# A change to a kernel

A Trainium2 kernel in raw Bass. Each change is traced through the code before it is run; then its result is given, and at the end why.

## The inputs

From the reference program:

~~~python
D_MODEL = 1024
BATCH = 1
SEQ = 512
DEPTH = 2
N_A = max(1, DEPTH // 2)
N_B = DEPTH - N_A
HGRN_HEADS = 8
HGRN_DK = D_MODEL // HGRN_HEADS
HGRN_DV = D_MODEL // HGRN_HEADS
HGRN_FDIM = HGRN_HEADS * HGRN_DK
HGRN_CHUNK = 16
SB_HEADS = 8
SB_HEAD_DIM = 128
SB_DIM = SB_HEADS * SB_HEAD_DIM
SB_QBLOCK = 128
PEER_HEADS = 4
PEER_NKEYS = 128
PEER_N = PEER_NKEYS * PEER_NKEYS
PEER_DK = 256
PEER_TOPK = 16
PEER_TOKEN_BLOCK = 128
NORM_EPS = 1e-6
DEPTH_2 = 1
CONV_CH = 512
CONV_WIDTH = 31
N_HEADS = 8
N_KV_HEADS = 2
HEAD_DIM = 64
WINDOW = 128
ATTN_BLOCK = 128
N_GROUPS = 4
EXPERTS_PER_GROUP = 8
N_EXPERTS = N_GROUPS * EXPERTS_PER_GROUP
EXPERT_TOP_K = 2
D_FF_EXPERT = 512
MOE_BLOCK = 128
Q_DIM = N_HEADS * HEAD_DIM
KV_DIM = N_KV_HEADS * HEAD_DIM
IN_COLS = 2 * CONV_CH + Q_DIM + 2 * KV_DIM + 2 * D_MODEL
_drawn_inputs = setup_inputs
def setup_inputs(seed=0):
    out = dict(first_inputs(seed))
    for name, value in second_inputs(seed + 1).items():
        if name != "x":
            out[name + "_2"] = value
    return out
def setup_inputs(seed=0):
    import zlib
    import numpy as np
    out = dict(_drawn_inputs(seed))
    spreads = {}
    factors = {'norm_mix_g': 3.157,
     'norm_ffn_g': 3.292,
     'hgrn_onorm_g': 2.845,
     'kv_ada_b': 3.149,
     'kv_norm_g': 3.787,
     'ln_conv_g_2': 2.969,
     'ln_conv_b_2': 3.198,
     'sinks_2': 3.951,
     'b_expert_2': 9.667,
     'b_group_2': 3.629}
    for name, (base, spread) in spreads.items():
        noise = np.random.default_rng([zlib.crc32(name.encode()), seed]).standard_normal(out[name].shape)
        drawn = base * np.exp(spread * noise) if base else spread * noise
        out[name] = __import__('jax').numpy.asarray(drawn.astype(out[name].dtype))
    for name, factor in factors.items():
        out[name] = (out[name] * factor).astype(out[name].dtype)
    return out
~~~

## The kernel

This version passes the check below. Parts that the changes do not touch are left out, as marked.

~~~python
import concourse.bass as bass
from concourse import mybir
from contextlib import ExitStack
F32 = mybir.dt.float32
I32 = mybir.dt.int32
U32 = mybir.dt.uint32
ALU = mybir.AluOpType
ACT = mybir.ActivationFunctionType
AXIS_X = mybir.AxisListType.X
P = 128
D = 1024
SEQ = 512
# ... lines 13 to 24 left out
def build_program(nc, A, out):
    ctx = ExitStack()
    with ctx:
        sems = {}
        def sem(name):
            if name not in sems:
                sems[name] = ctx.enter_context(nc.semaphore(name))
            return sems[name]
# ... lines 33 to 43 left out
        psum = ctx.enter_context(nc.psum_tensor("psum", [P, 8, 512], F32))
        def mem(name, off, *dims, parts=(0, P), dt=None):
            pat, step = [], 1
            for d in reversed(dims):
                if isinstance(d, tuple):
                    pat.append([d[0], d[1]])
                    step = d[0] * d[1]
                else:
                    pat.append([step, d])
                    step *= d
            ap = bass.AP(arena, parts[0] * WORDS + layout[name] + off, [[WORDS, parts[1]]] + pat[::-1])
            return ap if dt is None else ap.bitcast(dt)
        def bank(b, off=0, *dims, parts=(0, P)):
            pat, step = [], 1
            for d in reversed(dims or (512,)):
                if isinstance(d, tuple):
                    pat.append([d[0], d[1]])
                    step = d[0] * d[1]
                else:
                    pat.append([step, d])
                    step *= d
            return bass.AP(psum, parts[0] * 4096 + b * 512 + off, [[4096, parts[1]]] + pat[::-1])
# ... lines 66 to 82 left out
        ada, kva, win = A["ada_w"], A["kv_ada_w"], A["hgrn_w_in"]
        KEYS0 = A["peer_subkeys"][0].rearrange("h p n d -> n (h p) d")
        for hf in range(2):
            add(f"hgrn_in{hf}", [w_rows(win[0], D * part, c) for part in (1, 0, 2, 3) for c in range(2)])
            columns = (lambda ap, n0, c: w_cols(ap, n0 + 512 * c)) if hf == 0 else w_rows
            add(f"hgrn_out{hf}", [columns(A["hgrn_w_out"][0], 0, c) for c in range(2)])
            queries = (f"peer_q0{hf}", [columns(A["peer_w_q"][0], 0, c) for c in range(2)])
# ... lines 90 to 94 left out
        for hf in range(2):
            add(f"kv{hf}", [w_rows(A["kv_w"], D * part, c) for part in range(2) for c in range(2)])
            add(f"sb_q{hf}", [w_rows(A["sb_w_q"][0], 0, c) for c in range(2)])
            add(f"sb_out{hf}", [w_rows(A["sb_w_out"][0], 0, c) for c in range(2)])
            add(f"peer_q1{hf}", [w_rows(A["peer_w_q"][1], 0, c) for c in range(2)])
            add(f"keys{hf}", [A["peer_subkeys"][1].rearrange("h p n d -> n (h p) d")])
        w2 = A["w_in_2"][0]
        for hf in range(2):
            add(f"in2{hf}", [w_cols(w2, 512), w_cols(w2, 0), w_cols(w2, 1024), w_cols(w2, 1536, 256)]
                + [w_cols(w2, 1792 + 512 * c) for c in range(4)])
            add(f"attn_out{hf}", [A["w_attn_out_2"][0].rearrange("(a j p) n -> a p j n", a=2, p=64)])
            add(f"conv_out{hf}", [A["w_conv_out_2"][0].rearrange("(k p) n -> p k n", p=P)])
            add(f"out2{hf}", [w_cols(A["w_out_2"][0], 512 * c) for c in range(2)])
# ... lines 108 to 111 left out
        def load_weights(sp):
            for i in range(len(stream)):
# ... lines 114 to 117 left out
                if i == marks["peer_q00"]:
                    sp.wait_ge(sem("a_pe"), a_pe(0, "dl11"))
                    sp.dma_start(QUERY_W, w_cols(A["peer_w_q"][0], 0)).then_inc(sem("query_w"), 16)
# ... lines 121 to 123 left out
        def load_weight(eng, i):
            src, dst = stream[i], wslot(i)
            if i in (marks["attn_out0"], marks["attn_out1"]):
                dst = dst.rearrange("p k n -> p (k n)").rearrange("p (j n) -> p j n", n=D)
                for a in range(2):
                    eng.dma_start(dst[64 * a:64 * a + 64], src[a]).then_inc(w_ready(i), 16)
# ... lines 130 to 138 left out
            eng.dma_start(dst, src).then_inc(w_ready(i), 16)
# ... lines 140 to 158 left out
        def enter(eng, n):
            if n:
                for e in ENG:
                    eng.wait_ge(sem(f"left_{e}"), n)
        def leave(eng, who):
            eng.drain().then_inc(sem(f"left_{who}"), 1)
        chained = {"dve": 0, "act": 0, "pool": 0}
        def linker(eng, who):
            def link(ins):
                chained[who] += 1
                ins.then_inc(sem(f"chain_{who}"), 1)
                eng.wait_ge(sem(f"chain_{who}"), chained[who])
# ... lines 171 to 175 left out
        H = lambda t, n0=0, n=D: mem("h", t * D + n0, n)
# ... lines 177 to 184 left out
        def setup_sp(sp):
            for at, n, row in ((48, 8, A["c"][0]), (64, 16, A["ada_b"][0, 0:2 * D]), (80, 8, A["norm_mix_g"][0]),
                               (56, 8, A["hgrn_lb_logits"][0]), (88, 8, A["hgrn_lb_logits"][1])):
# ... lines 188 to 190 left out
        def setup_pool(pool):
# ... lines 192 to 199 left out
            pool.iota(mem("iota", 0, 64), pattern=[[1, 64]], base=0, channel_multiplier=0,
                      allow_small_or_imprecise_dtypes=True)
            pool.memset(MASK(0, P), 1)
            pool.memset(MASK(1, 3 * P), 0)
            pool.memset(FIRST_OF_32, 0.0)
            link(pool.memset(mem("cols", COL_EPS + 1, 1), 1.0))
            pool.wait_ge(sem("ident"), 1)
            nf = mem("c_rep", 256, SEQ // CHUNK, CHUNK)
            pool.affine_select(out=nf, in_=nf, compare_op=ALU.not_equal, fill=0.0, base=0,
                               pattern=[[0, SEQ // CHUNK], [1, CHUNK]], channel_multiplier=0)
            pool.affine_select(out=mem("negtri", 0, P), in_=mem("negones", 0, P), compare_op=ALU.is_ge, fill=0.0,
                               base=0, pattern=[[-1, P]], channel_multiplier=1)
            pool.affine_select(out=mem("before", 0, P), in_=ones, compare_op=ALU.is_gt, fill=0.0,
                               base=0, pattern=[[1, P]], channel_multiplier=-1)
            cc = MASK(0, CPT, CHUNK)
            link(pool.affine_select(out=cc, in_=cc, compare_op=ALU.is_ge, fill=0.0, base=0,
                                    pattern=[[-CHUNK, CPT], [0, CHUNK]], channel_multiplier=1))
            link(pool.affine_select(out=cc, in_=cc, compare_op=ALU.is_ge, fill=0.0, base=0,
                                    pattern=[[CHUNK, CPT], [1, CHUNK]], channel_multiplier=-1))
            for q in range(GR):
                link(pool.tensor_copy(mem("cols", 72, 32, parts=(32 * q, 32)), mem("ident", 32 * q, 32, parts=(32 * q, 32))))
            link(pool.memset(NEGMASK, 0.0))
            link(pool.affine_select(out=NEGMASK, in_=NEGMASK, compare_op=ALU.is_gt, fill=NEG, base=0,
                                    pattern=[[1, P]], channel_multiplier=-1))
            for lv in range(1, LEVELS):
                w = CHUNK << (lv - 1)
                n = P // (2 * w)
                view = mem("not_first", lv * P + w, (2 * w, n), w, dt=I32)
                link(pool.memset(view, 1))
                link(pool.affine_select(out=view, in_=view, compare_op=ALU.is_ge, fill=0.0, base=0,
                                        pattern=[[-2 * w, n], [0, w]], channel_multiplier=1))
                link(pool.affine_select(out=view, in_=view, compare_op=ALU.is_ge, fill=0.0, base=w - 1,
                                        pattern=[[2 * w, n], [0, w]], channel_multiplier=-1))
# ... lines 233 to 250 stand in the diff
            act.activation(mem("cols", COL_LB, 8), mem("cols", COL_L0, 8), ACT.Sigmoid).then_inc(sem("lb"), 1)
            act.wait_ge(sem("consts"), 1)
        def setup_dve(dve):
            dve.wait_ge(sem("turned_columns"), 1)
            dve.tensor_copy(mem("tiny", 0, 104), bank(0, 0, 104)).then_inc(sem("columns"), 1)
            dve.wait_ge(sem("columns"), 1)
            dve.tensor_tensor(mem("cols", COL_L0, 8), mem("tiny", 56, 8), mem("tiny", 88, 8), ALU.subtract)\
               .then_inc(sem("lb"), 1)
            dve.wait_ge(sem("c_silu"), 1)
            dve.tensor_copy(mem("tiny", 128, KD, 32), mem("tiny", 104, (1, KD), (0, 32))).then_inc(sem("c_silu"), 1)
            dve.wait_ge(sem("lb"), 2)
            dve.tensor_scalar(mem("cols", COL_OMLB, 8), mem("cols", COL_LB, 8), -1.0, 1.0, ALU.mult, ALU.add)
            dve.wait_ge(sem("consts"), 1)
        def setup_pe(pe):
            pe.wait_ge(sem("ident"), 1)
            pe.wait_ge(sem("staged"), 160)
            pe.transpose(bank(0, 0, 104), STAGED(0, 104), mem("ident", 0, 104, parts=(0, 104))).then_inc(sem("turned_columns"), 1)
            pe.wait_ge(sem("c_silu"), 2)
            pe.wait_ge(sem("consts"), 1)
        def last_norm_act(act):
            for t in range(TT):
                act.wait_ge(sem("combined"), 2 * (t + 1))
                act.activation(mem("t", 2 * D, D), H(t), ACT.Square,
                               accum_out=mem("cols", COL_SS + t, 1)).then_inc(sem("norm_sq"), 1)
                act.wait_ge(sem("norm_sq"), t + 1)
                act.activation(mem("cols", COL_RMS + t, 1), mem("cols", COL_SS + t, 1), ACT.Sqrt, scale=1.0 / D,
                               bias=col(COL_EPS)).then_inc(sem("norm_rms"), 1)
        Q2 = 2 * PH
        NS = NSEL // GR
        PAIR = 2
        NR = 6
        TILES = 2 * TT
        RING = lambda n, k: mem(("r2", "r4", "r3")[n % NR // 2], (n % 2 * PAIR + k) * D, D)
# ... lines 284 to 300 left out
        def ring_filled(eng, n):
            eng.wait_ge(sem(f"ring{n % NR}"), 16 * PAIR * (n // NR + 1))
# ... lines 303 to 316 left out
        def route_dve(dve, t, link):
# ... lines 318 to 323 left out
                dve.wait_ge(sem("a_act"), a_act(t >= 2, "sc3" if t else "sc1"))
# ... lines 325 to 328 left out
            for half in range(2):
                for g in range(4 * half, 4 * half + 4):
# ... lines 331 to 384 left out
        U_TAB, V_TAB = (A[n].rearrange("l n d -> (l n) d") for n in ("peer_u", "peer_v"))
# ... lines 386 to 474 left out
        def sum_pe(pe, t, s):
# ... lines 476 to 482 left out
            for half in range(2):
                for g in range(GR):
                    last = pe.matmul(bank(ACC + half, 0, 512, parts=(32 * g, 32)),
                                     lhsT=mem("t", D + (s // 4 % 2) * 512 + (g * GR + s % 4) * 32, 32),
                                     rhs=RING(pairs[g // PAIR], g % PAIR)[:, half * 512:(half + 1) * 512],
                                     start=s == 0, stop=s == NS - 1, skip_group_check=True)
            last.then_inc(sem("v_used"), 1)
        def finish_dve(dve, t, link):
# ... lines 491 to 494 left out
            dve.tensor_tensor(H(t % TT), H(t % TT), bank(ACC, 0, D), ALU.add).then_inc(sem("acc_used"), 1)
# ... lines 496 to 510 left out
        def mod_source(j):
# ... lines 512 to 515 left out
            return w_cols(ada[l], 1024 * at + 512 * h), A["ada_b"][l:l + 1, 1024 * at + 512 * h:1024 * at + 512 * h + 512]
# ... lines 517 to 524 left out
        def mod_load(eng, j):
            eng.dma_start(MOD_W(j), mod_source(j)[0]).then_inc(sem(f"mod_w{j % 2}" if j >= FIRST_CHUNKS else f"mod_first{j}"), 16)
        def mod_arrived(eng, j):
            if j >= FIRST_CHUNKS:
                eng.wait_ge(sem(f"mod_w{j % 2}"), 16 * ((j - FIRST_CHUNKS) // 2 + 1))
            else:
                eng.wait_ge(sem(f"mod_first{j}"), 16)
# ... lines 532 to 554 left out
        def mod_stored(eng, j):
            eng.wait_ge(sem(f"mod_stored{j % 4}"), 16 * sum(i <= j and i % 4 == j % 4 for i in ROW_NO))
        def mods_stored(eng):
            for j in sorted(ROW_NO)[-4:]:
                mod_stored(eng, j)
# ... lines 560 to 640 left out
        LEAD_PE = (scan_pe_names(0) + ["ss00", "ss01"] + scan_pe_names(1) + ["o0", "ss10", "ss11", "o2", "o1",
                   "turn_2_0", "turn_2_1", "o3", "pq0", "pq1", "sc0", "sc1", "turn_2_2", "turn_2_3", "pq2", "pq3", "sc2", "sc3"])
# ... lines 643 to 659 left out
        a_pe, a_act, a_dve = by_half(A_PE), by_half(A_ACT), by_half(A_DVE)
        A_LAST_USE = [["f_", "f3", "q_", "q3", "v_", "v3", "g_", "g3"] + tail
                      for tail in (["o1", "o3", "pq3"], ["o_", "o3", "pq_", "pq3", "kt1"])]
# ... lines 663 to 669 left out
            c, w = i // 2, row_half(first + i // 2)
            if i % 2 == 0:
                w_arrived(pe, first + c)
            for b in (i % 2 * 2, i % 2 * 2 + 1):
                for m in (2 * b, 2 * b + 1):
                    for k in range(4):
                        last = pe.matmul(bank(b, (m % 2) * 256, 256), lhsT=w[:, k, m * P:(m + 1) * P], rhs=rhs(4 * c + k),
                                         start=c == 0 and m % 2 == 0 and k == 0, stop=c == 1 and k == 3, skip_group_check=True)
                if c:
                    did(last)
            if i == 1:
                did(last)
        def by_token_pe(pe, first, i, lhs, did):
            c, w = i // 2, row_half(first + i // 2)
            if i % 2 == 0:
                w_arrived(pe, first + c)
            for b in (i % 2 * 2, i % 2 * 2 + 1):
                for k in range(4):
                    last = pe.matmul(bank(b), lhsT=lhs(4 * c + k, (b % 2) * P, P), rhs=w[:, k, (b // 2) * 512:(b // 2) * 512 + 512],
                                     start=c == 0 and k == 0, stop=c == 1 and k == 3, skip_group_check=True)
                if c:
                    did(last)
            if i == 1:
                did(last)
        def pairs_late():
            for i in range(4):
                yield (2 * i - 4, 2 * i - 3) if i >= 2 else ()
        def first_pe(pe, hf):
            on_act = lambda name: pe.wait_ge(sem("a_act"), a_act(hf, name))
            on_dve = lambda name: pe.wait_ge(sem("a_dve"), a_dve(hf, name))
            did = lambda ins: ins.then_inc(sem("a_pe"), 1)
            head = lambda n, h, o=0, w=256: ab(n, hf, h * 256 + o, w)
            on_dve("raw1")
            pe.wait_ge(sem("a_act"), a_act(0, "sc3" if hf else "skt1"))
# ... lines 704 to 711 stand in the diff
                if i < 2:
                    on_act(f"f{2 * i + 1}")
                project_pe(pe, first + 2, i, lambda k: head("X", k), did)
                yield
            for i in range(4):
                if i < 2:
                    on_act(f"q{2 * i + 1}")
                by_token_pe(pe, first + 4, i, lambda k, o, n: head("X", k, o, n), did)
                yield
            for i in range(4):
                if i < 2:
                    on_dve(f"v{2 * i + 1}")
                project_pe(pe, first + 6, i, lambda k: head("X", k), did)
                yield
            for lv in range(LEVELS):
                if lv == 0:
                    on_act("g3")
                    on_dve("zero")
                for i in range(2):
                    if lv:
                        on_dve(f"lev{lv - 1}{i}")
                    for a in range(2):
                        for j in range(4):
                            h = 4 * a + j
                            last = pe.matmul(bank(2 * i + a, j * P, P), lhsT=head("F" if lv else "KN", h, i * P, P),
                                             rhs=head("Q", h, i * P, P), start=True, stop=True)
                        did(last)
                yield
            on_dve("lev31")
            if hf == 0:
                yield from lead_pe(pe, on_act, on_dve, did)
                return
            for i in range(2):
                final = (hf, i) == (1, 1)
# ... lines 746 to 820 left out
            def out(i, c, b):
                w_arrived(pe, marks["hgrn_out0"] + c)
                did(matmuls(pe, bank(b), lambda k: head("X", k, i * P, P), lambda k: wslot(marks["hgrn_out0"] + c)[:, k, :], KD))
# ... lines 824 to 879 left out
            yield
            on_act("x2_3")
            queries(1, 0)
            mod_sum_pe(pe, 26)
            queries(1, 1)
            yield
            on_act("sc1")
            scores(1)
            yield
            yield
        def keys_pe(pe):
            pe.wait_ge(sem("keys_in"), 16)
            for a in range(2):
                for j in range(4):
                    last = pe.transpose(bank(2 + a, j * P, P), KEYS_RAW[:, 4 * a + j, :], ident)
                last.then_inc(sem("a_pe"), 1)
        def keys_act(act):
            for a in range(2):
                act.wait_ge(sem("a_pe"), a_pe(0, f"kt{a}"))
                act.activation(SKTA(4 * a, 512), bank(2 + a), ACT.Copy).then_inc(sem("a_act"), 1)
        def first_act(act, hf):
            on_pe = lambda name: act.wait_ge(sem("a_pe"), a_pe(hf, name))
            on_dve = lambda name: act.wait_ge(sem("a_dve"), a_dve(hf, name))
            on_self = lambda name: act.wait_ge(sem("a_act"), a_act(hf, name))
            did = lambda ins: ins.then_inc(sem("a_act"), 1)
            pair = lambda n, i: ab(n, hf, i * 512, 512)
            act.wait_ge(sem(f"x_in{hf}"), 16)
            if hf:
                act.wait_ge(sem("mod_out"), NCHUNK)
            for i in range(2):
                rms_act(act, 2 * hf + i, ab("C", 1, i * D, D) if hf else mem("t", D, D), f"sq{i}", on_self, did)
            act.wait_ge(sem("mod_out"), 4)
            for k in range(KD):
                if k % 2 == 0:
# ... lines 914 to 919 stand in the diff
                    on_pe(f"f{i}")
                    did(act.activation(pair("F", i), bank(i), ACT.Sigmoid))
                yield
            for two in pairs_late():
                for i in two:
                    on_pe(f"q{i}")
                    did(act.activation(pair("Q", i), bank(i), ACT.Silu))
                if 3 not in two:
                    yield
            for i in range(4):
                on_dve(f"fg{2 * i + 1}")
                did(act.activation(pair("C", i), pair("F", i), ACT.Ln))
            yield
            for i in range(4):
                on_dve(f"cum{i}")
                did(act.activation(pair("KN", i), pair("C", i), ACT.Exp))
                did(act.activation(mem("c_rep", 32 * i, 32), LASTS(i), ACT.Exp))
                if i % 2:
                    yield
            for i in range(4):
                on_dve(f"qd{i}")
                did(act.activation(pair("KN", i), pair("C", i), ACT.Exp, scale=-1.0))
            yield
            for i in range(4):
                on_dve(f"re{i}")
                did(act.activation(pair("C", i), pair("C", i), ACT.Exp))
            yield
            for i in range(3):
                yield
            on_pe("g3")
            for i in range(4):
                did(act.activation(pair("X", i), bank(i), ACT.Silu))
            yield
            for lv in range(LEVELS):
# ... lines 954 to 1028 left out
        def first_dve(dve, hf, link):
            on_pe = lambda name: dve.wait_ge(sem("a_pe"), a_pe(hf, name))
            on_act = lambda name: dve.wait_ge(sem("a_act"), a_act(hf, name))
# ... lines 1032 to 1038 left out
            for i in range(2):
# ... lines 1040 to 1042 left out
                did(dve.tensor_scalar(ab("V", hf, i * D, D), H(t), mem("cols", COL_RSTD + t, 1), None, ALU.mult))
# ... lines 1044 to 1131 left out
        def lead_dve(dve, on_pe, on_act, on_self, did, link):
# ... lines 1133 to 1154 left out
            def added(i, c, b):
                on_pe(f"o{i + 2 * c}")
                link(dve.tensor_tensor(bank(b), bank(b), mod(MOD0["g1"], 512 * c, 512), ALU.mult))
                return dve.tensor_tensor(H(i, 512 * c, 512), H(i, 512 * c, 512), bank(b), ALU.add)
            def normed(i):
                on_act(f"rms2_{i}")
                link(dve.reciprocal(mem("cols", COL_RSTD + i, 1), mem("cols", COL_RMS + i, 1)))
                link(dve.scalar_tensor_tensor(XN(i), H(i), mem("cols", COL_RSTD + i, 1), mod(MOD0["sc2"]), ALU.mult, ALU.mult))
# ... lines 1163 to 1170 left out
            added(0, 0, 0)
# ... lines 1172 to 1174 left out
            did(added(0, 1, 1))
# ... lines 1176 to 1178 left out
            added(1, 0, 2)
            yield
            did(added(1, 1, 1))
# ... lines 1182 to 1186 left out
        def rms_act(act, t, junk, name, on_self, did):
            did(act.activation(junk, H(t), ACT.Square, accum_out=mem("cols", COL_SS + t, 1)))
# ... lines 1189 to 1243 left out
        def tail_dve(dve, hf, on_pe, on_act, did, link, rows):
            for two in pairs_late():
                for i in two:
# ... lines 1247 to 1249 left out
                    add = dve.tensor_tensor(H(t, 512 * (i // 2), 512), H(t, 512 * (i // 2), 512), bank(i), ALU.add)
# ... lines 1251 to 1253 left out
            for i in range(2):
# ... lines 1255 to 1257 left out
                link(dve.scalar_tensor_tensor(XN(t), H(t), mem("cols", COL_RSTD + t, 1), mod(rows["sc2"]), ALU.mult, ALU.mult))
# ... lines 1259 to 1285 left out
        B_LAST_USE = ["k_", "k3", "v_", "v3", "q_", "q3", "o_", "o3", "pq_", "pq3", "kt1"]
# ... lines 1287 to 1294 left out
                pe.wait_ge(sem("a_act"), a_act(1, "sc3"))
# ... lines 1296 to 1346 left out
        def block_act(act, hf):
# ... lines 1348 to 1353 left out
            for i in range(2):
                t = 2 * hf + i
                did(act.activation(XN(t), H(t), ACT.Square, accum_out=mem("cols", COL_SS + t, 1)))
# ... lines 1357 to 1364 left out
            for i in range(2):
                t = 2 * hf + i
                on_self(f"rs_{i}")
                did(act.activation(mem("r1", t * D, D), H(t), ACT.Copy, scale=mem("cols", COL_RSTD + t, 1)))
# ... lines 1369 to 1437 left out
        CV = lambda c, o, n: mem("r6", c * PADW + o, n)
        K_2 = lambda t0, n, parts=(0, P): mem("r6", CC * PADW + t0, n, parts=parts)
        V_2 = lambda blk, c0=0, n=P: mem("r6", CC * PADW + 5 * P + blk * P + c0, n)
        C_SMALL = CC * PADW + 10 * P
        CCOL = lambda c, r, n=1: mem("r6", C_SMALL + c * CROWS + r, n)
        st2 = lambda off, h, n=2: mem("r6", C_SMALL + 136 + (h % 2) * 64 + off, n)
        SINKS = lambda h=0, n=1: mem("r6", C_SMALL + 264 + h, n)
        MIX2C = lambda k=0, n=1: mem("r6", C_SMALL + 272 + k, n)
        CONV_ROWS = mem("moda", 3 * D, 512, parts=(0, CROWS))
        SQ2 = lambda c: mem("moda", 3 * D + c * 256, 256)
        FINAL_ROW, FFN_ROW, LAST_ROW = (mem("moda", i * D, D) for i in range(3))
        X6 = lambda hf, k, o=0, n=256: mem("r1", hf * 2 * D + k * 256 + o, n)
        Y2 = lambda hf, c, n=256: mem("r0", hf * 2 * D + c * 256, n)
        QO = lambda hf, j, o=0, n=256, parts=(0, P): mem("r0", hf * 2 * D + D + j * 256 + o, n, parts=parts)
        S2 = lambda hf, h, o=0, *dims: mem("r1", (h % 2) * 512 + o, *(dims or (512,)))
        PT2 = lambda hf, h, o=0, n=512: mem("r1", D + (h % 2) * 512 + o, n)
        GC = lambda m, o=0, n=256: mem("r5", m * 256 + o, n)
        GA = lambda m, o=0, n=256: mem("r5", 2 * D + m * 256 + o, n)
        HEAD = lambda h: (64 * (h // 4), 64)
        NGRP, EPG = 4, 8
        NE = NGRP * EPG
        NL = NGRP + NE
        LOGITS = lambda t: m2(M_LG + t * NL, NL)
        ATT2 = [(j, h) for j in range(AH + 2) for h in (j - 2, j - 1, j)]
        def by_head2(order):
            return [f"{name}{j - lag}" for j in range(AH + 2) for lag, name in order if 0 <= j - lag < AH]
        GATES2 = ["gc0", "gc1", "gc2", "gc3", "ga0", "ga1", "ga2", "ga3"]
        apart = lambda order: GATES2 + by_head2(order)
        beside = lambda order, at: [n for j in range(AH + 2) for n in
                                    [f"{name}{j - lag}" for lag, name in order[:at] if 0 <= j - lag < AH] + GATES2[j:j + 1]
                                    + [f"{name}{j - lag}" for lag, name in order[at:] if 0 <= j - lag < AH]]
        PE_HEADS = ((0, "z"), (1, "tr"), (2, "av"))
        ACT_HEADS = ((1, "pt"), (2, "oe"), (0, "ex"))
        C_PE = [(four("turn") + ["g0", "g1", "a0", "a1", "q0", "q1", "kk", "vv"] + heads
# ... lines 1472 to 1478 stand in the diff
                 for norms, heads, last in (
                     (["sq5_0", "rms5_0", "sq5_1", "rms5_1", "sq6_0", "rms6_0", "sq6_1", "rms6_1"], apart(ACT_HEADS),
                      ["sq7_0", "rms7_0", "sq7_1", "rms7_1"] + [f"x7_{k}" for k in range(KD)]),
                     (["sq5_0", "rms5_0", "sq6_0", "rms6_0", "sq5_1", "rms5_1", "sq6_1", "rms6_1"],
                      [n for n in beside(ACT_HEADS, 3) if n[:2] != "ga"] + four("ga") + four("sc"),
                      ["sq7_0", "rms7_0", "x7_4", "x7_5", "sq7_1", "rms7_1", "x7_6", "x7_7"]))]
        C_DVE = [(norms + ["cv0", "cv1"]
                  + by_head2(((1, "sec"), (0, "fs"), (0, "fm"))) + middle + four("mc")
                  + last + ["lg0", "lg1"])
                 for norms, middle, last in (
                     (["h5_0", "h5_1", "raw0", "raw1"], four("ma") + ["cen", "nrm"], ["h0", "h1", "xn0", "xn1"]),
                     (["h5_0", "raw0", "h5_1", "raw1"], ["cen", "ma0", "ma1", "nrm", "ma2", "ma3"], ["h0", "xn0", "h1", "xn1"]))]
        c_pe, c_act, c_dve = by_half(C_PE), by_half(C_ACT), by_half(C_DVE)
        LN_BANKS = ((0, 1), (2, 4))
        C_LAST_USE = ["g1", "a1", "q1", "vv", "gc1", "gc3", "ga1", "ga3", "ma3", "mc3", "o1", "o3"]
        def window_pool(pool):
            link = linker(pool, "pool")
            pool.wait_ge(sem("a_dve"), a_dve(1, "lev31"))
            link(pool.iota(RW, pattern=[[1, 2 * P]], base=-P, channel_multiplier=-1, allow_small_or_imprecise_dtypes=True))
            link(pool.affine_select(out=RW, in_=RW, compare_op=ALU.is_ge, fill=NEG, base=P, pattern=[[-1, 2 * P]],
                                    channel_multiplier=1))
            link(pool.affine_select(out=RW, in_=RW, compare_op=ALU.is_ge, fill=NEG, base=-1, pattern=[[1, 2 * P]],
                                    channel_multiplier=-1))
            pool.sem_inc(sem("window"), 1)
        RW = mem("not_first", 256, 2 * P)
        def second_pe(pe, hf):
            on_act = lambda name: pe.wait_ge(sem("c_act"), c_act(hf, name))
            on_dve = lambda name: pe.wait_ge(sem("c_dve"), c_dve(hf, name))
            did = lambda ins: ins.then_inc(sem("c_pe"), 1)
            def turned_both(src):
                for b in range(4):
                    for k in (2 * b, 2 * b + 1):
                        for i in range(2):
                            last = pe.transpose(bank(b, (k % 2) * 256 + i * P, P), src(2 * hf + i, k), ident)
# ... lines 1513 to 1539 left out
            else:
                pe.wait_ge(sem("c_dve"), c_dve(0, "lg1"))
# ... lines 1542 to 1631 left out
                    product(first + 8, b, QO)
                    yield
                on_dve("ma3")
                conv_sum()
                yield
                conv_squares()
                yield
                yield
            else:
                conv_sum()
                for b in range(2):
                    product(first + 8, b, QO)
                conv_squares()
                for b in range(2, 4):
                    product(first + 8, b, QO)
            on_act("silu")
            on_act("lnrms")
            for b in range(4):
                if hf:
                    on_dve(f"ma{b}")
                product(first + 9, b, Y2)
                yield
            on_dve("mc3")
            if hf:
                def out(i, c):
                    if i == 0:
                        w_arrived(pe, first + 10 + c)
                    did(matmuls(pe, bank(2 * i + c), lambda k: GC(k, i * P, P), lambda k: wslot(first + 10 + c)[:, k, :], KD))
                def turned_7(i):
                    on_dve(f"xn{i}")
                    for a in range(2):
                        for j in range(4):
                            last = pe.transpose(bank(4 + 2 * i + a, j * P, P), mem("r0", (2 + i) * D + (4 * a + j) * P, P), ident)
                        did(last)
# ... lines 1666 to 1676 stand in the diff
                return
            for g in range(4):
                i = first + 10 + g // 2
                if g % 2 == 0:
                    w_arrived(pe, i)
                did(matmuls(pe, bank(g), lambda k: GC(k, (g % 2) * P, P), lambda k: wslot(i)[:, k, :], KD))
                yield
            yield
            on_dve("xn1")
            turned_both(lambda t, k: mem("r0", t * D + k * P, P))
            yield
            on_act("x7_7")
            for i in range(2):
                did(matmuls(pe, bank(i, 0, NL), lambda k: GA(k, i * P, P), ROUTER, KD))
            yield
        def second_act(act, hf):
            on_pe = lambda name: act.wait_ge(sem("c_pe"), c_pe(hf, name))
            on_dve = lambda name: act.wait_ge(sem("c_dve"), c_dve(hf, name))
            on_self = lambda name: act.wait_ge(sem("c_act"), c_act(hf, name))
            did = lambda ins: ins.then_inc(sem("c_act"), 1)
            def rms(i, name, junk="r1"):
                t = 2 * hf + i
                did(act.activation(mem(junk, t * D, D), H(t), ACT.Square, accum_out=mem("cols", COL_SS + t, 1)))
                on_self(f"sq{name}{i}")
                did(act.activation(mem("cols", COL_RMS + t, 1), mem("cols", COL_SS + t, 1), ACT.Sqrt, scale=1.0 / D,
                                   bias=col(COL_EPS)))
            if hf:
                act.wait_ge(sem("c_dve"), c_dve(0, "lg1"))
                for i in range(2):
                    act.wait_ge(sem("acc_used"), TT + 3 + i)
                    rms(i, "5_")
                    on_dve(f"h5_{i}")
                    rms(i, "6_")
            else:
# ... lines 1711 to 1811 left out
        def second_dve(dve, hf, link):
# ... lines 1813 to 1823 left out
                        ins = dve.tensor_scalar(Y2(hf, c), CV(c, 256 * hf, 256), CCOL(c, 0), CCOL(c, CW), ALU.mult, ALU.add)
                    else:
                        dve.wait_ge(sem("tap"), hf * len(TAPS) + q - CC + 1)
                        ins = dve.scalar_tensor_tensor(Y2(hf, c), CV(c, 256 * hf + i, 256), CCOL(c, i), Y2(hf, c), ALU.mult, ALU.add)
                    ins.then_inc(sem("tap"), 1)
            if hf == 0:
                dve.wait_ge(sem("c_const"), 16 * C_LOADS)
                dve.wait_ge(sem("window"), 1)
                dve.memset(mem("r6", 0, (PADW, CC), CW - 1), 0.0)
                dve.memset(K_2(0, P), 0.0)
                dve.memset(V_2(0), 0.0)
                dve.drain().then_inc(sem("conv_pad"), 1)
            yield
            def last_scaled(i):
                t = 2 * hf + i
                on_act(f"rms5_{i}")
                rstd(t)
                did(dve.scalar_tensor_tensor(H(t), H(t), mem("cols", COL_RSTD + t, 1), FINAL_ROW, ALU.mult, ALU.mult))
            def raw_scaled(i):
                t = 2 * hf + i
                on_act(f"rms6_{i}")
                rstd(t)
                did(dve.tensor_scalar(mem("r0", t * D, D), H(t), mem("cols", COL_RSTD + t, 1), None, ALU.mult))
            if hf:
                for i in range(2):
                    last_scaled(i)
                    raw_scaled(i)
                    yield
            else:
                for i in range(2):
                    last_scaled(i)
                yield
                for i in range(2):
                    raw_scaled(i)
# ... lines 1858 to 1863 stand in the diff
                on_pe(f"a{b}")
                on_act(f"g{b}")
# ... lines 1866 to 1872 stand in the diff
                h = j - 1
                if 0 <= h < AH:
                    on_act(f"ex{h}")
                    link(dve.tensor_tensor(st2(24, h), st2(8, h), st2(16, h), ALU.add))
                    link(dve.reciprocal(st2(24, h), st2(24, h)))
                    for i in range(2):
                        last = dve.tensor_scalar(S2(hf, h, i * 256, 256), S2(hf, h, i * 256, 256), st2(24 + i, h, 1), None, ALU.mult)
                    did(last)
                h = j
                if h < AH:
                    on_pe(f"z{h}")
                    if h >= 2:
                        on_pe(f"tr{h - 2}")
                    did(dve.scalar_tensor_tensor(S2(hf, h, 0, 2, 256), mem("not_first", 256, (0, 2), (1, 256)), SLOPE[h],
                                                 bank(h % 2, 0, 2, 256), ALU.mult, ALU.add))
                    on_self(f"fs{h}")
                    if hf == 0:
                        link(dve.memset(S2(hf, h, 0, P), NEG))
                    link(dve.tensor_reduce(st2(0, h), S2(hf, h, 0, 2, 256), AXIS_X, ALU.max))
                    did(dve.tensor_scalar(st2(0, h), st2(0, h), SINKS(h), -1.0, ALU.max, ALU.mult))
                taps((10 if hf else 18) + j)
                yield
            def attn_gated(b):
                on_pe(f"ma{b}")
                on_act(f"ga{b}")
                did(dve.tensor_tensor(GA(2 * b, 0, 512), GA(2 * b, 0, 512), bank(b), ALU.mult))
            def conv_centred():
                on_pe("ln1")
                for c in range(CC):
                    last = dve.scalar_tensor_tensor(Y2(hf, c), bank(LN_BANKS[hf][0], 0, 256), -1.0 / 512, Y2(hf, c), ALU.mult, ALU.add)
                did(last)
            def conv_normed():
                on_act("lnrms")
                link(dve.reciprocal(S2(hf, 0, 0, 256), S2(hf, 0, 0, 256)))
                on_self("cen")
                for c in range(CC):
                    last = dve.tensor_tensor(Y2(hf, c), Y2(hf, c), S2(hf, 0, 0, 256), ALU.mult)
                did(last)
            if hf == 0:
                for b in range(4):
                    attn_gated(b)
                    taps(28 + b)
                    yield
                conv_centred()
                yield
                yield
                conv_normed()
                yield
            else:
                conv_centred()
                for b in range(2):
                    attn_gated(b)
                conv_normed()
                for b in range(2, 4):
                    attn_gated(b)
            for b in range(4):
                on_pe(f"mc{b}")
                if hf:
                    on_act(f"sc{b}")
                link(dve.tensor_tensor(GC(2 * b, 0, 512), GC(2 * b, 0, 512), bank(b), ALU.mult))
                did(dve.tensor_tensor(GC(2 * b, 0, 512), GC(2 * b, 0, 512), GA(2 * b, 0, 512), ALU.add))
                yield
            def normed_7(i):
                t = 2 * hf + i
                on_act(f"rms7_{i}")
# ... lines 1938 to 1948 stand in the diff
                    on_pe(f"o{g}")
                    add = dve.tensor_tensor(H(g % 2, 512 * (g // 2), 512), H(g % 2, 512 * (g // 2), 512), bank(g), ALU.add)
                    if g >= 2:
                        did(add)
                    yield
                for i in range(2):
                    normed_7(i)
            yield
            yield
            for i in range(2):
                on_pe(f"lg{i}")
                did(dve.tensor_tensor(LOGITS(2 * hf + i), bank(i, 0, NL), RB, ALU.add))
            yield
        C_LOADS = 12
        def second_loads(act):
            act.wait_ge(sem("b_dve"), b_dve(1, "xn1"))
            act.wait_ge(sem("b_pe"), b_pe(1, "sc3"))
            act.wait_ge(sem("b_act"), b_act(1, "sc3"))
            got = lambda ins: ins.then_inc(sem("c_const"), 16)
            got(act.dma_start(mem("moda", 3 * D, 512, parts=(0, CW)), A["w_dw_2"][0].rearrange("w a c -> w (a c)")))
            for i, name in enumerate(("b_dw_2", "ln_conv_g_2", "ln_conv_b_2")):
                got(act.dma_start(mem("moda", 3 * D, 512, parts=(CW + i, 1)), A[name][0:1]))
            got(act.dma_start(FINAL_ROW, A["final_norm_g"].rearrange("(a n) -> a n", a=1).broadcast_to([P, D])))
            got(act.dma_start(FFN_ROW, A["g_ffn_2"][0:1].broadcast_to([P, D])))
            got(act.dma_start(MIX2C(0, KD), A["g_mix_2"][0].rearrange("(k p) -> p k", p=P), allow_slow_non_contiguous=True))
            got(act.dma_start(SINKS(0, AH), A["sinks_2"][0:1].broadcast_to([P, AH])))
            got(act.dma_start(m2(M_ROUTER, (NL, KD), NGRP), A["w_group_2"][0].rearrange("(k p) n -> p k n", p=P),
                              allow_slow_non_contiguous=True))
            got(act.dma_start(m2(M_ROUTER + NGRP, (NL, KD), NE), A["w_expert_2"][0].rearrange("(k p) n -> p k n", p=P)))
            got(act.dma_start(m2(M_ROUTER + KD * NL, NGRP), A["b_group_2"][0:1].broadcast_to([P, NGRP])))
            got(act.dma_start(m2(M_ROUTER + KD * NL + NGRP, NE), A["b_expert_2"][0:1].broadcast_to([P, NE])))
        STEPS = 4 * NS
        SEGS = 35
        seg_step = lambda i: (1 + int(i * 1.35) if i < 13 else 19 + int((i - 13) * 1.4) if i < 23 else 32 + int((i - 23) * 1.2))
# ... lines 1983 to 2181 left out
        def route2_act(act):
            act.dma_start(LAST_ROW, A["g_final_2"].rearrange("(a n) -> a n", a=1).broadcast_to([P, D])).then_inc(sem("g_in"), 16)
# ... lines 2184 to 2252 left out
        eg = A["w_gate_2"][0].rearrange("e (p k) n -> e p (k n)", p=P)
        eu = A["w_up_2"][0].rearrange("e (p k) n -> e p (k n)", p=P)
        ed = A["w_down_2"][0].rearrange("e (p k) n -> e p (k n)", p=P)
# ... lines 2256 to 2268 left out
        def expert_weights_sp(sp, qs):
            for q in qs:
# ... lines 2271 to 2279 left out
                if (e, m) == (2, 0):
                    sp.wait_ge(sem("c_pe"), c_pe(1, "o3"))
                if (e, m) == (1, 0):
                    sp.wait_ge(sem("c_dve"), c_dve(1, "lg1"))
# ... lines 2284 to 2322 left out
        def n_blocks(eng):
            return eng.value_load(m2(M_TOT, 1, dt=I32)[0:1], min_val=NE, max_val=MAXB)
# ... lines 2325 to 2362 left out
        def experts_pool(pool):
            n = n_blocks(pool)
            for q in range(4):
                pool.dma_start(mem("moda", 1536, 64, parts=(0, 1)), A["g_final_2"].rearrange("(a n) -> a n", a=1)[:, 0:64])\
# ... lines 2367 to 2383 left out
        def combine_dve(dve):
            link = linker(dve, "dve")
            def normed(t):
                dve.wait_ge(sem("norm_rms"), t + 1)
                link(dve.reciprocal(mem("cols", COL_RSTD + t, 1), mem("cols", COL_RMS + t, 1)))
                dve.scalar_tensor_tensor(H(t), H(t), mem("cols", COL_RSTD + t, 1), LAST_ROW, ALU.mult, ALU.mult)\
                   .then_inc(sem("norm_xn"), 1)
            dve.wait_ge(sem("g_in"), 16)
            for t in range(TT):
                dve.wait_ge(sem(f"y_back{t}"), 16 * TOPE)
                for k in range(TOPE):
# ... lines 2395 to 2397 left out
                    dve.scalar_tensor_tensor(H(t), BACK(i), m2(M_W + i, 1), H(t),
# ... lines 2399 to 2402 left out
        nothing = lambda eng: None
# ... lines 2404 to 2413 left out
        def _(sp):
# ... lines 2415 to 2417 left out
            for t in range(TT):
                sp.wait_ge(sem("norm_xn"), t + 1)
                sp.dma_start(out[0, t * P:(t + 1) * P, :], H(t)).then_inc(sem("stored"), 16)
# ... lines 2421 to 2467 left out
~~~

## The check

Each version is built for the chip and then run in the instruction-level simulator with its race detector on. The run must end, and the outputs must be finite and agree with the reference within bounds. A version can fail by a data race, a semaphore race, a deadlock, NaN or inf, wrong values, a read of memory that it has not written, or a refusal by the build. The simulator fills memory that was never written with NaN and refuses most reads of bytes that still belong to an earlier tile. The race detector takes semaphore waits and drains, with what follows from them, as order. Queue order serves between TensorE's matmuls and transposes, except in the row-tile case below; on another engine it does not order a compute instruction's write after an earlier compute instruction's read, whatever the distance. It also counts as data races, when nothing orders them, two engines on one PSUM bank and 32-partition quadrant, reads included; two matmuls from different row tiles of one tiling mode into one bank and quadrant; and two Pool instructions in which different Q7 cores both read or both write the same 16 partitions, the cores being counted from each operand's start partition. A wait on an engine's compute instruction covers its earlier compute instructions. Most reads of SBUF or PSUM bytes last written under another tensor's name are refused, padding included.

## Change 1, to the kernel above

~~~diff
--- before.py
+++ after.py
@@ -233,18 +233,17 @@
             for q in range(4):
                 pool.memset(mem("cols", 121, 1, parts=(32 * q, 1)), 1.0)
             pool.drain().then_inc(sem("consts"), 1)
+        def x_half(eng, half):
+            eng.dma_start(mem("h", 2 * D * half, 2, D), A["x"][0].rearrange("(t p) d -> p t d", p=P)[:, 2 * half:2 * half + 2])\
+                .then_inc(sem(f"x_in{half}"), 16)
         def setup_act(act):
-            def x_half(half):
-                act.dma_start(mem("h", 2 * D * half, 2, D), A["x"][0].rearrange("(t p) d -> p t d", p=P)[:, 2 * half:2 * half + 2])\
-                    .then_inc(sem(f"x_in{half}"), 16)
             for at, n, row in ((0, 16, A["kv_ada_b"]), (16, 16, A["ada_b"][1, 0:2 * D]),
                                (32, 8, A["kv_norm_g"]), (40, 8, A["norm_mix_g"][1]), (96, 8, A["hgrn_onorm_g"][0])):
                 act.dma_start(STAGED(at, n), row.rearrange("(k p) -> k p", p=P)).then_inc(sem("staged"), 16)
-            x_half(0)
+            x_half(act, 0)
             act.dma_start(KEYS_RAW, KEYS0).then_inc(sem("keys_in"), 16)
             act.dma_start(mem("r1", 0, 2 * D, parts=(0, 1)), A["norm_ffn_g"].rearrange("(a l) n -> a (l n)", a=1))\
                 .then_inc(sem("gains_in"), 16)
-            x_half(1)
             act.wait_ge(sem("columns"), 1)
             act.activation(mem("tiny", 104, KD), mem("tiny", 48, KD), ACT.Silu).then_inc(sem("c_silu"), 1)
             act.wait_ge(sem("lb"), 1)
@@ -704,8 +703,9 @@
             turned_both_pe(pe, lambda i, k: ab("V", hf, i * D + k * P, P), did)
             yield
             first = marks[f"hgrn_in{hf}"]
-            on_act("x7")
             for i in range(4):
+                if i < 2:
+                    on_act(("x3", "x7")[i])
                 project_pe(pe, first, i, lambda k: head("X", k), did)
                 yield
             for i in range(4):
@@ -914,6 +914,8 @@
                     on_pe(f"turn{k // 2}")
                 did(act.activation(ab("X", hf, k * 256, 256), bank(k // 2, (k % 2) * 256, 256), ACT.Identity,
                                    scale=MODC("sc1_0", k), bias=MODC("sh1_0", k)))
+            if hf == 0:
+                x_half(act, 1)
             yield
             for two in pairs_late():
                 for i in two:
@@ -1472,7 +1474,7 @@
                  + middle + four("mc") + last)
                 for heads, middle, last in ((apart(PE_HEADS), four("ma") + ["ln1", "ln2"], four("o") + four("turn7_") + ["lg0", "lg1"]),
                                             (beside(PE_HEADS, 1), ["ln1", "ma0", "ma1", "ln2", "ma2", "ma3"],
-                                             ["o0", "o1", "o2", "turn7_0", "turn7_1", "o3", "lg0", "turn7_2", "turn7_3", "lg1"]))]
+                                             ["o0", "o2", "o1", "o3", "turn7_0", "turn7_1", "lg0", "turn7_2", "turn7_3", "lg1"]))]
         C_ACT = [(norms + [f"x6_{k}" for k in range(KD)]
                   + ["g0", "g1", "q0", "q1", "kk", "vv"] + heads + four("ysq") + ["lnrms", "silu"]
                   + last)
@@ -1666,11 +1668,10 @@
                 def logits(i):
                     on_act(("x7_5", "x7_7")[i])
                     did(matmuls(pe, bank(i, 0, NL), lambda k: GA(k, i * P, P), ROUTER, KD))
-                out(0, 0)
-                out(0, 1)
-                out(1, 0)
+                for c in range(2):
+                    for i in range(2):
+                        out(i, c)
                 turned_7(0)
-                out(1, 1)
                 logits(0)
                 turned_7(1)
                 logits(1)
@@ -1858,6 +1859,8 @@
                 yield
             yield
             yield
+            if hf == 0:
+                yield
             dve.wait_ge(sem("conv_pad"), 1)
             dve.wait_ge(sem("conv_cols"), 1)
             for b in range(2):
@@ -1866,7 +1869,7 @@
                 did(dve.tensor_tensor(mem("r6", 2 * b * PADW + CW - 1 + 256 * hf, (PADW, 2), 256), bank(2 + b, 0, 2, 256),
                                       mem("r0", hf * 2 * D + 2 * b * 256, 2, 256), ALU.mult))
                 yield
-            for i in range(3 if hf else 11):
+            for i in range(3) if hf else range(1, 11):
                 taps(7 + i)
                 yield
             for j in range(AH + 2):
@@ -1938,11 +1941,13 @@
                 rstd(t)
                 did(dve.scalar_tensor_tensor(mem("r0", t * D, D), H(t), mem("cols", COL_RSTD + t, 1), FFN_ROW, ALU.mult, ALU.mult))
             if hf:
+                def added(i, c):
+                    on_pe(f"o{2 * i + c}")
+                    return dve.tensor_tensor(H(2 + i, 512 * c, 512), H(2 + i, 512 * c, 512), bank(2 * i + c), ALU.add)
+                added(0, 0)
+                added(1, 0)
                 for i in range(2):
-                    for c in range(2):
-                        on_pe(f"o{2 * i + c}")
-                        add = dve.tensor_tensor(H(2 + i, 512 * c, 512), H(2 + i, 512 * c, 512), bank(2 * i + c), ALU.add)
-                    did(add)
+                    did(added(i, 1))
                     normed_7(i)
             else:
                 for g in range(4):
~~~

### Trace

1. The hunks in order.
 - Setup: `x_half` becomes a shared helper taking an engine. The load of x tiles 2 and 3 (`h` words 2*D to 4*D, semaphore `x_in1`) leaves `setup_act`.
 - `first_pe`: the single wait `x7` before the first projection becomes `x3` before trip 0 and `x7` before trip 1. Banks 0 to 3 and buffer X are touched.
 - `first_act`: for hf 0, `x_half(act, 1)` is issued after the eight X activations.
 - `C_PE`, second-half list: order of the `o` and `turn7` names.
 - `second_pe`, hf 1: all four `out` calls come before `turned_7(0)`.
 - `second_dve`, hf 0: one more `yield` before `cv0`, and the tap loop goes from `range(11)` to `range(1, 11)`.
 - `second_dve`, hf 1: residual adds in the order (0,0), (1,0), (0,1), (1,1).

2. Late x load. `x_in1` still gets exactly one increment of 16. `first_act` begins with `act.wait_ge(sem(f"x_in{hf}"), 16)`. For hf 1 that needs 16, and it stands on the same ACT queue. Could it be reached before the DMA is issued? The hf 0 body issues the DMA before the first `yield` that follows the X activations. That DMA's ACT predecessors are `mod_out` and `turn` waits, none of which needs tiles 2 or 3 in the printed lines. The hf 1 body also waits `mod_out` at `NCHUNK`, a later state. The DVE read of `H(t)` for t = 2, 3 in `first_dve` scales by RSTD, which derives from the ACT sum of squares taken after `x_in1`. The first read of these bytes therefore follows the full count of 16, which the Trainium skill (DMA page) gives as the point at which all data has landed. Closed by the `x_in` wait.

3. Does the moved DMA overwrite live bytes? It writes `h` tiles 2 and 3, which the printed setup uses for nothing else. The early junk target is `mem("t", D, D)`, and the gains row is in `r1`. No printed line puts scratch in `h`. The DMA is legal on ACT, an HWDGE issuer with no cast.

4. First projection, trip by trip. `project_pe` with i = 0 has c = 0, banks 0 and 1, and `rhs(0..3)`. With i = 1 it has c = 0, banks 2 and 3, and `rhs(0..3)`. With i = 2 it has c = 1, banks 0 and 1, and `rhs(4..7)`; i = 3 uses banks 2 and 3.
 The X activation for k reads `bank(k // 2, ...)`, so x0 to x3 read banks 0 and 1, and x4 to x7 read banks 2 and 3. Trip 0 needs X0..X3 written and banks 0, 1 drained, and `x3` gives both. While ACT reads banks 2 and 3 for x4..x7, PE writes only 0 and 1, so there is no bank conflict. Trip 1 writes banks 2 and 3 after `x7`, and trip 2 reads X4..X7 after it too.
 The f activations wait for `f{i}` from PE, and those stay later on ACT. There is one `did` per k, so x3 is the fourth of the eight increments ending at x7. Closed.

5. Name order against emission for hf 1. `out(i, c)` writes `bank(2 * i + c)`. The loop gives (0,0), (1,0), (0,1), (1,1), which is o0, o2, o1, o3. Then `turned_7(0)` does two increments (turn7_0, turn7_1), then lg0, then two more, then lg1. The new list reads exactly so. Were it off by one, a DVE wait could pass early; it is not.

6. Weights in `out`. `w_arrived` runs when i == 0, at (0,0) for c = 0 and (0,1) for c = 1, each before its first reader. `C_LAST_USE` ends in `"o1", "o3"`. Slot `first + 10` is last read by o2, which now precedes o1. Slot `first + 11` is last read by o3. Both releases cover their readers.

7. External waiter: `sp.wait_ge(sem("c_pe"), c_pe(1, "o3"))` before expert load (2, 0). Its count is now smaller, because turn7_0 and turn7_1 no longer precede o3. Does that load need those transposes? They read `r0` at 2*D. The transposes of tile 3 from `r0` and the logits reads of GA already followed o3 in the old order, so the wait was protecting the output weights. All four outputs still precede it. The destination of (2, 0) is in left-out lines; nothing printed makes it `r0` words 2*D to 3*D.

8. Banks around the outputs. All outputs follow `on_dve("mc3")`, which ends the DVE reads of banks 0 to 3. Writes go 0, 2, 1, 3. DVE reads bank 0 after o0, bank 2 after o2, bank 1 after o1 and bank 3 after o3, so each read follows its bank's last matmul, with PE then in another bank. `turned_7(0)` uses banks 4 and 5.
 `logits(0)` writes bank 0 after `x7_5`, which follows turn7, xn0 and the adds of banks 0, 2 and 1. `logits(1)` writes bank 1 after `x7_7`, which is later still. No collision.

9. DVE side, hf 1. `added(0,0)`, `added(1,0)`, then `did(added(0,1))` = h0, `normed_7(0)` = xn0, `did(added(1,1))` = h1, xn1. The list is `["h0", "xn0", "h1", "xn1"]`, so it agrees. The adds without increments touch disjoint column halves of H(2) and H(3), and the next `did` covers both, since a wait on a compute instruction covers earlier compute instructions on that engine.
 Cycle check: xn0 needs o0, o2, o1 and rms7_0. PE issues all four outputs with no wait on xn0, and ACT's sq7_0 needs h0 only. There is no cycle.

10. Extra `yield` for hf 0 before `cv0`. One tap step is dropped, so the count of yields in the generator is unchanged: +1 and -1. Everything from `taps(8)` on keeps its place. `cv0` and `cv1` fall one segment later on DVE, and `C_DVE` is unaffected because their order is unchanged. A PE or ACT wait on cv1 would only wait longer. A cycle would need other DVE work in that segment to wait for PE work behind cv, and no printed line shows such work.

11. Taps for hf 0. Old arguments: 7..17, 18..27, 28..31, which is 25 steps. New ones: 8..31. Is the share of step 7 lost?
 Each tap waits `hf * len(TAPS) + q - CC + 1` on `tap`. If `taps(n)` issued a fixed slice for n alone, and the slice for n = 7 held the initial `tensor_scalar` ops, dropping n = 7 would lose them and the next wait would never be met. If it issues from a cursor up to a quota for n, call 8 catches up. The selecting lines of `taps` are left out.
 Two printed facts bear on it. The arguments follow the generator's step number rather than starting at zero, and hf 1 covers the same list in steps 7..19. Both fit a quota by step; neither proves it. With a catch-up, the first tap comes after cv1 as before, Y2 is written after the cv products have read `r0`, and the `tap` totals stay `len(TAPS)` per half. This stays open on unseen lines.

12. Weighing. The reordered outputs, the split x wait and the late load all close on printed lines. The riskiest new access is trip 0's write of banks 0 and 1 while ACT still reads banks 2 and 3; `("x3", "x7")[i]` closes it. The one open fault is the dropped `taps(7)`, which would show as a hang on `tap` if its slice were fixed and held the initial `tensor_scalar` ops. No printed line establishes that fault, so the forecast is a pass with that reservation.

Verdict before the run: it passes the check (chance of passing: 73 in 100).

### Result

The version passed the check. It also gave the right result on a Trainium2 chip.

## Why change 1 passed

A near version failed with a data race:

~~~text
PsumBankConflict: PSUM bank conflict (core 0): PE WRITE(psum) and the earlier Activation READ(psum) both use PSUM bank 2, partitions 0-31, and nothing orders them: the earlier instruction is Activation instruction #22 and engine PE is only synchronized with Activation instructions through #20.
Prior Instruction I-8931 : ACT Activation out=[dt.float32@arena_set+27904:[[53056, 128], [1, 256]]] in=[dt.float32@psum_set+1280:[[4096, 128], [1, 256]], dt.float32@arena_set+52741:[[53056, 128], [1, 1]], dt.float32@arena_set+52749:[[53056, 128], [1, 1]], 0] func=ActivationFunctionType.Identity  update:S[a_act]++1
[cut]
~~~

From that version to this one:

~~~diff
--- before.py
+++ after.py
@@ -705,6 +705,6 @@
             first = marks[f"hgrn_in{hf}"]
             for i in range(4):
-                if i != 1:
-                    on_act("x7" if i else "x3")
+                if i < 2:
+                    on_act(("x3", "x7")[i])
                 project_pe(pe, first, i, lambda k: head("X", k), did)
                 yield
~~~

The easiest break is the split wait in `first_pe`. ACT builds X from `bank(k // 2, (k % 2) * 256, 256)`, so x0 to x3 read banks 0 and 1, and x4 to x7 read banks 2 and 3. `project_pe` writes banks 0 and 1 on trip 0 and banks 2 and 3 on trip 1. `on_act(("x3", "x7")[i])` under `if i < 2` puts `x7` before trip 1, and that wait also covers trips 2 and 3, which read X4 to X7.

The near version waited under `if i != 1`: `x3` at trip 0, nothing at trip 1, `x7` at trips 2 and 3. Its message names an ACT Identity read at psum offset 1280, which is 2 * 512 + 256: bank 2, second half, k = 5. PE was synchronized through #20 and the read is #22. So #20 is likely x3 and #22 is x5. The unordered write is likely trip 1's matmul into bank 2.

The deciding rule is that two engines on one PSUM bank and quadrant need an order. The message states it, and the Trainium skill's PSUM page gives such an overlap as a hardware error. The passing version gave the right result on the chip; the near version on a chip is not run.

The trace in hindsight. The forecast was right. Step 4 decided it: it matched trips to banks and closed them with `x3` and `x7`. No step's conclusion is false. Step 11's sentence "Each tap waits" is too wide: the printed wait on `tap` stands only in the `else` branch, and the `tensor_scalar` branch shows none. Step 2 is incomplete: among the ACT predecessors of the moved load it lists "`mod_out` and `turn` waits", but `x_in0` and the waits of `setup_act` also precede it. Steps 2, 7, 9 and 10 rested partly on left-out lines. Step 11 left open whether `taps` catches up by step; its counts, 25 calls before and 24 after, recount correctly. The pass settles for the simulator that dropping `taps(7)` hangs nothing and loses no taps, and that the expert load (2, 0) and the later `cv0` are safe there; the correct chip result agrees.

To carry over. When one wait is split across loop trips so that matmuls start earlier, list for each trip the PSUM banks it writes as well as the operands it reads, and check that the wait before that trip covers the other engine's last read of those banks.
